# A change to a kernel

A Trainium2 kernel in Tile. Each change is traced through the code before it is run; then its result is given, and at the end why.

## The inputs

From the reference program:

~~~python
D_MODEL = 1024
BATCH = 1
SEQ = 512
DEPTH = 2
GRID_W = 64
CTX_LEN = 256
BRANCH = 256
MIX_WIDTH = 4 * BRANCH
CONV_K = 3
ATT_HEADS = 4
ATT_KV_HEADS = 2
HEAD_DIM = 64
ROPE_THETA = 10000.0
Q_BLOCK = 128
HG_HEADS = 4
HG_DK = BRANCH // HG_HEADS
HG_DV = BRANCH // HG_HEADS
HG_CHUNK = 64
FN_GROUPS = 4
FN_DIM = BRANCH // FN_GROUPS
EPS = 1e-6
IN_SPLITS = (256, 256, 256, 256,
             256, 128, 128, 256,
             256, 256, 256, 256, 256,
             256, 256)
IN_COLS = 3584
DEPTH_2 = 1
MEM_LEN = 256
ATTN_HEADS = 8
ATTN_KV_HEADS = 2
ATTN_HEAD_DIM = 64
ATTN_GROUP = ATTN_HEADS // ATTN_KV_HEADS
WINDOW = 128
ATTN_BLOCK = 128
DN_HEADS = 4
DN_HEAD_K = 128
DN_HEAD_V = 128
DN_CONV = 5
DN_CHUNK = 64
N_DIRS = 2
CROSS_HEADS = 4
CROSS_HEAD_DIM = D_MODEL // CROSS_HEADS
D_FF = -(-8 * D_MODEL // (3 * 256)) * 256
ATTN_WIDTH = ATTN_HEADS * ATTN_HEAD_DIM
DN_WIDTH = DN_HEADS * DN_HEAD_V
MIX_WIDTH_2 = ATTN_WIDTH + DN_WIDTH
_drawn_inputs = setup_inputs
def setup_inputs(seed=0):
    out = dict(first_inputs(seed))
    for name, value in second_inputs(seed + 1).items():
        if name != "x":
            out[name + "_2"] = value
    return out
def setup_inputs(seed=0):
    import zlib
    import numpy as np
    out = dict(_drawn_inputs(seed))
    spreads = {}
    factors = {'ctx': 6.41,
     'q_norm_g': 8.0,
     'k_norm_g': 8.0,
     'hgrn_lb': 4.22,
     'hgrn_norm_g': 2.711,
     'g_dn_out_2': 4.08,
     'attn_sink_2': 41.129,
     'g_mix_post_2': 3.407,
     'g_cross_pre_2': 4.478,
     'g_mem_2': 2.889,
     'g_cross_post_2': 12.92,
     'g_ffn_pre_2': 10.842,
     'g_ffn_post_2': 22.671}
    for name, (base, spread) in spreads.items():
        noise = np.random.default_rng([zlib.crc32(name.encode()), seed]).standard_normal(out[name].shape)
        drawn = base * np.exp(spread * noise) if base else spread * noise
        out[name] = __import__('jax').numpy.asarray(drawn.astype(out[name].dtype))
    for name, factor in factors.items():
        out[name] = (out[name] * factor).astype(out[name].dtype)
    return out
~~~

## The kernel

This version passes the check below. Parts that the changes do not touch are left out, as marked.

~~~python
from contextlib import ExitStack
from itertools import chain
import numpy as np
import concourse.bass as bass
import concourse.tile as tile
from concourse import mybir
F32 = mybir.dt.float32
F32R = mybir.dt.float32r
BF16 = mybir.dt.bfloat16
I32 = mybir.dt.int32
AF = mybir.ActivationFunctionType
ALU = mybir.AluOpType
# ... lines 13 to 16 left out
S = 512
CTX = 256
T = S + CTX
# ... lines 20 to 57 left out
        same = (s // (2 * h)) == (u // (2 * h))
        mk[lv, 0] = same & (s % (2 * h) < h) & (u % (2 * h) >= h)
        mk[lv, 1] = same & (s % (2 * h) >= h) & (u % (2 * h) < h)
    same = (s // 8) == (u // 8)
# ... lines 62 to 98 left out
class Slots:
    def __init__(self, **places):
        self.places = places
    def tile(self, shape, dt, tag, **kw):
        return self.places[tag].pop(0)()
class K:
    order = ((0, 1), (2, 3))
    korder = (4, 5, 6, 7, 0, 1, 2, 3)
    def __init__(self, tc, I, out, dbg=None):
        self.tc, self.nc, self.I, self.out = tc, tc.nc, I, out
        self.dbg = dbg or (lambda name, ap: None)
        self.pool_lo = False
    def build(self):
        tc = self.tc
        with ExitStack() as es:
            self.cst = es.enter_context(tc.tile_pool(name="cst", bufs=1))
            self.wp = es.enter_context(tc.tile_pool(name="wp", bufs=2))
            self.dr = es.enter_context(tc.tile_pool(name="dr", bufs=1, space=DRAM))
            self.wbufs = 2
            self.xp = es.enter_context(tc.tile_pool(name="xp", bufs=8))
            self.hd = [self.dr.tile([T, D], F32, tag=f"hd{l}", name=f"hd{l}") for l in range(1)]
            self.xd = [self.dr.tile([S, D], F32, tag=f"xd{k}", name=f"xd{k}") for k in range(3)]
            self.ps = es.enter_context(tc.tile_pool(name="ps", bufs=2, space=PSUM, reuse_waits="tile"))
            self.part1()
            with tc.tile_pool(name="ps2", bufs=2, space=PSUM, reuse_waits="tile") as self.ps_s:
                self.part2()
    def psum(self, tag, shape, name=None):
        w = int(np.prod(shape[1:]))
        full, bufs = (1024, self.scbufs) if tag == "sc" else (512, 2)
        t = (self.ps if tag in ("mm", "tr") else self.ps_s).tile([128, full], F32, tag=tag, name=name or tag, bufs=bufs)
        v = t[: shape[0], :w]
        if len(shape) == 3:
            v = v.rearrange("p (a b) -> p a b", b=shape[2])
        elif len(shape) == 4:
            v = v.rearrange("p (a b c) -> p a b c", b=shape[2], c=shape[3])
        elif len(shape) == 5:
            v = v.rearrange("p (a b c d) -> p a b c d", b=shape[2], c=shape[3], d=shape[4])
        return v
    def mm3(self, out, ah, al, bh, bl, start, stop):
        mm = self.nc.tensor.matmul
        mm(out, ah, bh, start=start, stop=False)
        mm(out, ah, bl, start=False, stop=False)
        mm(out, al, bh, start=False, stop=stop)
    def split(self, src, hi, lo, eng=None):
        self.nc.scalar.activation(hi, src, AF.Copy)
        (eng or self.nc.vector).tensor_tensor(lo, src, hi.bitcast(F32), ALU.subtract)
    def load_early(self):
        nc, cst, I = self.nc, self.cst, self.I
# ... lines 147 to 151 left out
        cps = self.psum("sm", [128, 128])
# ... lines 153 to 177 left out
    def load_late(self, tp):
        nc, cst, I = self.nc, self.cst, self.I
# ... lines 180 to 185 left out
        cps = self.psum("sm", [128, 128])
# ... lines 187 to 202 left out
        t = self.wp.tile([128, kk, cols], F32, tag="raw", name="raw", bufs=2)
# ... lines 204 to 215 left out
    def wsplit(self, raw_view):
# ... lines 217 to 220 left out
        for k0 in range(0, shp[1], per):
            n = min(per, shp[1] - k0)
            src = raw_view[:, k0:k0 + n]
            hi, lo = (self.wp.tile([128, 512], F32R, tag=t, name=t, bufs=2 * self.wbufs)[:, :n * cols] for t in ("wh", "wl"))
# ... lines 225 to 240 left out
        tr = self.psum("tr", [128, 4, 128])
# ... lines 242 to 280 left out
        for _ in side:
# ... lines 282 to 284 left out
    def mod_rest(self):
        nc, w = self.nc, self.I["w_mod"]
        self.gd_ = [self.dr.tile([2, 1024], F32, tag=f"gate{l}", name=f"gate{l}") for l in range(2)]
        def gates(l):
            acc = self.mp.tile([128, 512], F32, tag="macc", name="macc", bufs=2)
            self.mod_rows(acc, l, 2048, 2)
            for k2 in range(4):
                raw = self.wp.tile([128, 2, 1024], F32, tag="raw", name="raw", bufs=2)
# ... lines 293 to 308 left out
        acc = self.mp.tile([128, 512], F32, tag="macc", name="macc", bufs=2)
        for k in range(8):
            raw = self.wp.tile([128, 2048], F32, tag="raw", name="raw", bufs=2)
# ... lines 312 to 325 left out
    def rowscale(self, h, pool):
        nc = self.nc
        junk = pool.tile([128, 1024], F32, tag="junk", name="junk", bufs=1)
        st = pool.tile([128, 2], F32, tag="st", name="st", bufs=4)
        nc.scalar.activation(junk, h, AF.Square, accum_out=st[:, 0:1])
# ... lines 331 to 347 left out
                t = pool.tile([128, w], F32, tag="xt", name="xt", bufs=3)
# ... lines 349 to 359 left out
        ps = [self.psum(t, [128, 512], "gl") for t in tags]
# ... lines 361 to 376 left out
    def unit_cp(self, srcs, perm=False):
        raw = self.wraw(srcs, 8, 256)
        if not perm:
            return [self.wsplit(raw[:, :, 128 * j:128 * j + 128]) for j in range(2)]
        rv = raw.rearrange("p k (h g d) -> p k g h d", h=2, g=2)
        return [self.wsplit(rv[:, :, g]) for g in range(2)]
# ... lines 383 to 386 left out
    def part1(self):
        tc, nc, I = self.tc, self.nc, self.I
        with ExitStack() as es:
            self.mp = es.enter_context(tc.tile_pool(name="mp", bufs=1))
# ... lines 391 to 403 left out
        nc, I = self.nc, self.I
        A, B = self.mod_first(sp, self.start_ctx(sp))
        self.xh, self.xl = self.xt_tiles(True)
# ... lines 407 to 414 left out
    def start_ctx(self, sp):
        nc, I = self.nc, self.I
        self.xc = sp.tile([128, 8, CTX], F32, tag="xc", name="xc", bufs=1)
        xs = []
        for i in range(2):
            h = sp.tile([128, 1024], F32, tag="h", name="h", bufs=6)
            nc.sync.dma_start(h, I["ctx"][0, 128 * i:128 * i + 128, :])
            xs.append(h)
        yield
        for h in xs:
            self.rowscale(h, sp)
        for k in range(8):
            tr = self.psum(("mm", "tr")[k % 2], [128, 256])
# ... lines 428 to 433 left out
            yield
    def layer(self, l):
        tc, nc, I = self.tc, self.nc, self.I
# ... lines 437 to 440 left out
        with self.psum_pool(), tc.tile_pool(name="hg", bufs=2, reuse_waits="tile") as hp:
            self.hgrn(l, w_in, need, hp)
        n = T if need else S
        with tc.tile_pool(name="yh", bufs=1, reuse_waits="tile") as self.yhp:
            with self.psum_pool(2), tc.tile_pool(name="at", bufs=2, reuse_waits="tile") as ap:
                self.attention(l, w_in, need, ap)
                early = [self.split_y(self.yhp, k, n) for k in self.korder[:3]]
                if l:
                    self.mkp = ap
                    for _ in range(4):
                        next(self.mem)
            with self.psum_pool(), tc.tile_pool(name="ow", bufs=2, reuse_waits="tile") as op:
                self.out_proj(l, need, early, op)
    def split_z(self, z, pr):
        zh, zl = zip(*z)
# ... lines 456 to 462 stand in the diff
        lo = self.mp.tile([128, T], F32R, tag="y", name="yl", bufs=9)
        self.split(self.y[k][:, :n], h, lo[:, :n], self.nc.gpsimd if k % 3 == 2 else None)
        return h, lo
    def gemm_rows(self, ps, yh, yl, wu, i, h, start, stop):
        sl = slice(128 * i, 128 * i + 128)
        for k in range(4):
            self.mm3(ps, yh[4 * h + k][:, sl], yl[4 * h + k][:, sl], *wu[k], start and k == 0, stop and k == 3)
# ... lines 470 to 472 left out
        raw = self.wp.tile([128, 4, 512], F32, tag="raw", name="raw", bufs=2)
# ... lines 474 to 480 left out
    def out_proj(self, l, need, early, op):
        nc, I = self.nc, self.I
        gd = self.gd_[l]
        ys = early + [self.split_y(op, k, T if need else S) for k in self.korder[len(early):]]
        yh, yl = zip(*ys)
        gt = []
        for s in range(2 if need else 1):
            g = op.tile([128, 1024], F32, tag="gt", name="gt")
            nc.sync.dma_start(g, gd[s:s + 1, :].to_broadcast([128, 1024]))
            gt.append(g)
# ... lines 491 to 493 left out
        xh, xl = self.xt_tiles(need)
        units = iter([(c, hf) for _ in range(2) for c in range(2) for hf in range(2)])
        split = lambda: self.wsplit(self.out_raw(l, *u)) if (u := next(units, None)) else None
        w = split()
        for grp in (((4, 5), (0, 1)), ((2, 3),)) if need else (((0, 1),), ((2, 3),)):
            hs, ss = {}, {}
            order = [i for pr in grp for i in pr]
            for i in order:
                h = op.tile([128, 1024], F32, tag="hn", name="hn", bufs=4)
                if l:
                    src = self.hd[0][128 * i:128 * i + 128, :]
                else:
                    src = I["ctx"][0, 128 * (i - 4):128 * (i - 4) + 128, :] if i >= 4 else I["x"][0, 128 * i:128 * i + 128, :]
                nc.sync.dma_start(h, src)
                hs[i] = h
                ss[i] = op.tile([128, 8], F32, tag="ss", name="ss", bufs=6)
# ... lines 510 to 548 left out
        self.xh, self.xl = xh, xl
    def memkv(self, mk):
        nc, I = self.nc, self.I
# ... lines 552 to 554 left out
        for i in range(2):
# ... lines 556 to 558 left out
            for j in range(2):
                junk = mk.tile([128, 512], F32, tag="fd", name="junk", bufs=2)
# ... lines 561 to 567 left out
        self.kd = self.dr.tile([128, 8, 256], F32, tag="kd", name="kd")
        self.vd = self.dr.tile([128, 2, 1024], F32, tag="vd", name="vd")
        w = I["w_ckv_2"][0]
        for j2 in range(4):
# ... lines 572 to 592 left out
        raw = self.wraw([(0, src)], 8, 256)
# ... lines 594 to 602 left out
    def hgrn(self, l, w_in, need, hp):
# ... lines 604 to 611 left out
        qs = [None, None]
# ... lines 613 to 662 left out
    def hgrn_pair(self, l, j, kk, lf, q, ivt, need, nt, hp):
# ... lines 664 to 675 left out
        for d in range(2):
            St = hp.tile([128, 64, 24], F32, tag="S", name="S")
# ... lines 678 to 681 left out
            for (c0, n) in ((512, 256), (0, 512)):
# ... lines 683 to 743 left out
                kd = hp.tile([128, 512], F32, tag="Kd", name="Kd", bufs=1)[:, :n]
# ... lines 745 to 805 left out
        on = big[:, :768].rearrange("p (i h v) -> p i h v", i=6, h=2)
        for p in range(2):
            ov = o[:, p, :64 * nt]
            sq = big[:, 768 + 384 * p:1152 + 384 * p].rearrange("p (i v) -> p i v", v=64)[:, :nt]
# ... lines 810 to 824 left out
    def gate(self, tiles, w, need, perm=False):
# ... lines 826 to 830 left out
    def attention(self, l, w_in, need, ap):
# ... lines 832 to 835 left out
        for i, ps in self.tp_panel(w_in[:, 1280:1536]):
            nc.scalar.activation(kv[:, i, :], ps, AF.Copy)
        self.fill()
        sq = ap.tile([128, 6, 128], F32, tag="aq2", name="ksq", bufs=2)
# ... lines 840 to 846 left out
        q = [ap.tile([128, T], F32, tag="PT", name="aq", bufs=3) for _ in range(2)]
# ... lines 848 to 850 left out
        for g in range(2):
            q2.append(ap.tile([128, T], F32, tag="aq2", name="aq2"))
# ... lines 853 to 855 left out
            if g == 0:
                kT = ap.tile([128, T], F32, tag="P", name="kT", bufs=2)
# ... lines 858 to 878 left out
        kh, qs = [], {}
# ... lines 880 to 887 left out
                t = ap.tile([128, 128 * nq], F32R, tag="qs", name="qs", bufs=4)
# ... lines 889 to 897 left out
        for i in ((4, 5) if need else ()) + (0, 1, 2, 3):
            k0, nk = (0, 6) if i < 4 else (4, 2)
            for g in range(2):
                PTs = []
                for h in range(2):
                    hs = slice(64 * h, 64 * h + 64)
                    s_ = self.psum("sc", [128, 1024])
                    for c0 in range(0, 128 * nk, 512):
                        n = min(512, 128 * nk - c0)
                        ks = slice(128 * k0 + c0, 128 * k0 + c0 + n)
# ... lines 908 to 915 left out
                    P = ap.tile([128, T], F32, tag="P", name="P", bufs=2)
# ... lines 917 to 919 left out
                    PT = ap.tile([128, T], F32, tag="PT", name="PT", bufs=3)
# ... lines 921 to 938 left out
        for _ in other:
            pass
    def fourier_tabs(self, need, ap):
        nc, I = self.nc, self.I
# ... lines 943 to 953 left out
        nc, I = self.nc, self.I
# ... lines 955 to 1028 left out
    def part2(self):
        tc, nc, I = self.tc, self.nc, self.I
        with tc.tile_pool(name="mk", bufs=1, reuse_waits="tile") as mk:
# ... lines 1032 to 1035 left out
        with tc.tile_pool(name="yq", bufs=1, reuse_waits="tile") as self.ypool:
            self.order = ((1, 2), (0, 3))
            self.mix(self.ypool)
        with tc.tile_pool(name="co", bufs=8, reuse_waits="tile") as co:
            yh = [co.tile([128, S], F32R, tag="oh", name="oh") for _ in range(8)]
            yl = [co.tile([128, S], F32R, tag="ol", name="ol") for _ in range(8)]
            with tc.tile_pool(name="ca", bufs=2, reuse_waits="tile") as cp:
# ... lines 1043 to 1045 left out
            with tc.tile_pool(name="o3", bufs=2, reuse_waits="tile") as op:
# ... lines 1047 to 1060 left out
        raw = self.wp.tile([128, 4, 512], F32, tag="raw", name="raw", bufs=2)
# ... lines 1062 to 1067 left out
    def pair_gemm(self, ys, rawf, halves, alone=False):
        units = iter([(c, hf) for _ in self.order for c in range(2) for hf in halves])
        split = lambda: self.wsplit(rawf(*u)) if (u := next(units, None)) else None
# ... lines 1071 to 1079 left out
    def rows_gemm(self, prods, gain, xi, xo, gpre, op):
        nc = self.nc
        g = op.tile([128, 1024], F32, tag="pg", name="pg", bufs=1)
        nc.sync.dma_start(g, gain.to_broadcast([128, 1024]))
        self.xh, self.xl = self.xt_tiles()
        gp = ROWS[gpre]
        for pr in self.order:
# ... lines 1087 to 1093 left out
            for c in range(2):
                ps = next(prods)
                cs = slice(512 * c, 512 * c + 512)
                for i in pr:
                    junk = op.tile([128, 512], F32, tag="junk", name="junk", bufs=2)
                    nc.scalar.activation(junk, ps[i], AF.Square, accum_out=st[i][:, c:c + 1])
# ... lines 1100 to 1102 left out
            self.to_xT([xin[i] for i in pr], pr, self.xh, self.xl, self.col[:, gp:gp + 8], None, op)
# ... lines 1104 to 1112 left out
    def cp512(self, w):
        p = self.psum("mm", [128, 512])
        for k in range(8):
            self.mm3(p, *w[k], self.xh[k], self.xl[k], k == 0, k == 7)
        return p
# ... lines 1118 to 1128 stand in the diff
        self.next_unit = next_unit
        self.y = [yp.tile([128, S], F32, tag="y", name="y", bufs=9) for k in range(8)]
        with tc.tile_pool(name="wa", bufs=2, reuse_waits="tile") as wa, \
                tc.tile_pool(name="dn", bufs=1, reuse_waits="tile") as dp:
            raw = self.wraw([(0, w[:, 640:768]), (128, w[:, 2816:2832])], 8, 144)
            u = self.wsplit(raw)
            V = wa.tile([128, 4, 128], F32, tag="V", name="V", bufs=1)
            ab = dp.tile([128, 16, 4], F32, tag="ab", name="ab")
            for i in range(4):
                ps = self.psum("mm", [128, 144])
                sl = slice(128 * i, 128 * i + 128)
                for k in range(8):
                    self.mm3(ps, self.xh[k][:, sl], self.xl[k][:, sl], *u[k], k == 0, k == 7)
                if i == 3:
                    next_unit()
                nc.scalar.activation(V[:, i, :], ps[:, 0:128], AF.Copy)
                nc.vector.tensor_copy(ab[:, :, i], ps[:, 128:144])
            self.dn_gates(ab, dp)
            self.glb = dp.tile([128, 32], F32, tag="glb", name="glb")
            Ds = {(h, d): self.decay_rows(h, d) for h in range(4) for d in range(2)}
# ... lines 1149 to 1158 stand in the diff
            p = self.cp512(u)
            next_unit()
            nc.scalar.activation(ak, p, AF.Copy)
# ... lines 1162 to 1192 stand in the diff
    def mix_out(self, wa, dp):
        z = dp.tile([128, 8, 2, 256], F32R, tag="LT", name="z", bufs=1)
        ys = [self.split_z([(z[:, k, 0], z[:, k, 1]) for k in range(8)], self.order[0])]
        prods = self.pair_gemm(ys, self.mix_raw, (1, 0), True)
        first = [next(prods) for _ in range(2)]
        z = [dp.tile([128, 2, 256], F32R, tag=f"cp{g}{h}", name="z") for g in range(2) for h in range(4)]
        ys.append(self.split_z([(t[:, 0], t[:, 1]) for t in z], self.order[1]))
        new = lambda pool, tag, n: lambda: pool.tile([128, n], F32, tag=tag, name="ro", bufs=1)
        parts = {}
        def part(tag, j, n):
            def f():
                if tag not in parts:
# ... lines 1205 to 1215 stand in the diff
                p = self.psum("mm", [128, 512])
                for k in range(8):
# ... lines 1218 to 1228 stand in the diff
        pi_ = dp.tile([128, S, 2], I32, tag="LT", name="pos", bufs=1)
        p32 = I["positions_2"].bitcast(I32)
        nc.scalar.dma_start(pi_.rearrange("p s t -> p (s t)"), p32.to_broadcast([128, 2 * S]))
        a = wa.tile([128, S], F32, tag="rt", name="ra", bufs=2)
        n = wa.tile([128, S], F32, tag="rt", name="rn", bufs=2)
# ... lines 1234 to 1239 left out
        for _ in range(4):
# ... lines 1241 to 1246 left out
        nc.scalar.activation(self.rp2[:, 1], a, AF.Sin, scale=self.invf[:, 1:2])
# ... lines 1248 to 1250 left out
        nc.scalar.activation(self.rp2[:, 0], a, AF.Sin)
    def rotate(self, x, wa):
        nc = self.nc
        t = wa.tile([128, S], F32, tag="rt", name="rt", bufs=2)
        for a in range(4):
            b = a ^ 1
            nc.scalar.dma_start(t[32 * a:32 * a + 32], x[32 * b:32 * b + 32])
        nc.vector.tensor_tensor(t, t, self.rp2[:, 1], ALU.mult)
        nc.vector.tensor_tensor(x, x, self.rp2[:, 0], ALU.mult)
        nc.vector.tensor_tensor(x, x, t, ALU.add)
    def window_split(self, aq, ak):
        nc = self.nc
        half = [slice(0, 64), slice(64, 128)]
        kx = [self.xp.tile([128, S], F32R, tag="xl", name="kx") for _ in range(3)]
        qx = {}
        for n in range(2):
            a, b = half[n], half[1 - n]
            nc.scalar.activation(kx[n][a], ak[a], AF.Copy)
            nc.vector.tensor_copy(kx[n][b], kx[n][a].bitcast(F32))
            nc.vector.tensor_tensor(kx[2][a], ak[a], kx[n][a].bitcast(F32), ALU.subtract)
        for g in range(4):
            for n in range(2):
                a, b = half[n], half[1 - n]
                qx[g, n] = t = self.xp.tile([128, S], F32R, tag="xh", name="qx")
                nc.scalar.activation(t[a], aq[g][a], AF.Copy)
                nc.vector.tensor_tensor(t[b], aq[g][a], t[a].bitcast(F32), ALU.subtract)
        return qx, kx
    def window(self, qx, kx, V, wa):
        nc = self.nc
        nsk = wa.tile([128, 8], F32, tag="nsk", name="nsk", bufs=1)
        nc.vector.tensor_scalar(nsk, self.bc[:, 16:24], -1.0, None, ALU.mult)
        for i in (1, 2, 0, 3):
            b0, b1 = max(0, i - 1), min(3, i + 1)
            nk = b1 - b0 + 1
            for g in range(4):
                PTs = []
                for n in range(2):
                    hs = slice(64 * n, 64 * n + 64)
                    hd = 4 * n + g
                    s_ = self.psum("s", [128, 128 * nk])
                    masks = [(0, 0)] * (b0 < i) + [(nk - 1, 1)] * (b1 > i)
                    qi = qx[g, n][:, 128 * i:128 * i + 128]
                    ks = slice(128 * b0, 128 * b0 + 128 * nk)
                    nc.tensor.matmul(s_, qi, kx[n][:, ks], start=True, stop=False)
                    nc.tensor.matmul(s_, qi[hs], kx[2][hs, ks], start=False, stop=not masks)
                    for mi, (kb, m) in enumerate(masks):
                        nc.tensor.matmul(s_[:, 128 * kb:128 * kb + 128], self.identb, self.wmask[:, m],
                                         start=False, stop=mi == len(masks) - 1)
                    st = wa.tile([128, 8], F32, tag="st", name="st", bufs=8)
                    nc.vector.tensor_reduce(st[:, 0:1], s_, AX.X, ALU.max)
                    nc.vector.tensor_scalar(st[:, 1:2], st[:, 0:1], -0.125, nsk[:, hd:hd + 1], ALU.mult, ALU.min)
                    P = wa.tile([128, 512], F32, tag="aq", name="P", bufs=4)[:, :128 * nk]
                    nc.scalar.activation(P, s_, AF.Exp, scale=0.125, bias=st[:, 1:2], accum_out=st[:, 2:3])
                    nc.scalar.activation(st[:, 3:4], self.bc[:, 16 + hd:17 + hd], AF.Exp, bias=st[:, 1:2])
                    nc.vector.tensor_tensor(st[:, 4:5], st[:, 2:3], st[:, 3:4], ALU.add)
                    nc.vector.reciprocal(st[:, 5:6], st[:, 4:5])
                    nc.vector.tensor_scalar(P, P, st[:, 5:6], None, ALU.mult)
                    tr = self.psum("tr", [128, 128 * nk])
                    for ii in range(nk):
                        nc.tensor.transpose(tr[:, 128 * ii:128 * ii + 128], P[:, 128 * ii:128 * ii + 128], self.ident)
                    PT = wa.tile([128, 384], F32, tag="PT", name="PT", bufs=4)[:, :128 * nk]
                    nc.scalar.activation(PT, tr, AF.Copy)
                    PTs.append(PT)
                o = self.psum("tr", [128, 128])
                for n in range(2):
                    hs = slice(64 * n, 64 * n + 64)
                    for kb in range(nk):
                        nc.tensor.matmul(o[hs], V[:, b0 + kb, hs], PTs[n][:, 128 * kb:128 * kb + 128],
                                         start=(kb == 0), stop=(kb == nk - 1))
                nc.scalar.activation(self.y[g][:, 128 * i:128 * i + 128], o, AF.Copy)
                yield
    def dn_gates(self, ab, dp):
# ... lines 1323 to 1351 left out
        tr = self.psum("sm", [32, 128])
        nc.tensor.transpose(tr, self.gc, self.ident)
        gr = dp.tile([32, 128], F32, tag="gr", name="gr")
        nc.vector.tensor_copy(gr, tr)
# ... lines 1356 to 1372 stand in the diff
                    pad = dp.tile([128, 516], F32, tag="pad", name="pad", bufs=2)
                    nc.gpsimd.memset(pad[:, 0:2], 0.0)
                    nc.gpsimd.memset(pad[:, 514:516], 0.0)
                    ps = self.cp512(u)
# ... lines 1377 to 1383 stand in the diff
                            nc.scalar.activation(acc, ps, AF.Copy, scale=cw)
                        else:
                            nc.vector.scalar_tensor_tensor(acc, pad[:, t:t + 512], cw, acc, ALU.mult, ALU.add)
                    if grp == 2:
                        x = acc
                    else:
                        x = dp.tile([128, S], F32, tag=f"cp{grp}{h}", name="cp")
                    nc.scalar.activation(x, acc, AF.Silu)
                    if grp:
# ... lines 1393 to 1406 stand in the diff
                        nc.gpsimd.tensor_tensor(self.ri[:, hs], e, half, ALU.pow)
                        nc.vector.reciprocal(e, e)
                        nc.vector.tensor_tensor(self.bs[:, :, hs], e[:, None].to_broadcast([128, 2, 4]),
                                                self.beta.rearrange("p (d e) -> p d e", d=2)[:, :, hs], ALU.mult)
                    elif grp == 2:
# ... lines 1412 to 1418 stand in the diff
                            nc.tensor.matmul(sp[:, i:i + 1], sq[:, 128 * i:128 * i + 128], self.tri[:, 0, 127:128],
# ... lines 1420 to 1429 stand in the diff
        r0 = 16 * d + 4 * h
        for j, t in enumerate(gb):
            nc.sync.dma_start(t, self.gd[r0 + 2 * j:r0 + 2 * j + 2, :].rearrange("i t -> (i t)")[None, :].to_broadcast([128, 256]))
        return gb
    def decay(self, h, d, gb):
# ... lines 1435 to 1438 left out
        for j, t in enumerate(gb):
# ... lines 1440 to 1444 left out
    def dn_lower(self, k, Ds, dp):
# ... lines 1446 to 1453 left out
        for h in range(4):
            LT = LTa[:, :, 4 * h:4 * h + 4]
# ... lines 1456 to 1459 left out
            for d in range(2):
                self.decay(h, d, Ds[h, d])
                for i in range(4):
                    nc.vector.scalar_tensor_tensor(LT[:, d, i], G[:, i], self.bs[:, d, 4 * h + i:4 * h + i + 1], Ds[h, d][i // 2][:, 128 * (i % 2):128 * (i % 2) + 128],
                                                   ALU.mult, ALU.mult)
            l1 = l1s[:, h]
            for a in range(4):
                qs = slice(32 * a, 32 * a + 32)
# ... lines 1468 to 1471 left out
        U = dp.tile([128, 1056], F32, tag="M64", name="U")
        nc.sync.dma_start(U[:, :1024], blocks(ud))
        nc.vector.memset(U[:, 0:1024:33], 1.0)
        V = U.rearrange("p (b r) -> p b r", r=528)[:, :, :512].rearrange("p b (s t) -> p b s t", t=32)
# ... lines 1476 to 1493 left out
        C = dp.tile([128, 2, 16, 32], F32, tag="M64", name="C")
# ... lines 1495 to 1507 left out
    def dn_solve(self, q, k, kT, vT, MTa, AT, dp):
# ... lines 1509 to 1519 left out
        o = dp.tile([128, 2, S], F32, tag="M6", name="o")
        o = [o[:, 0], o[:, 1], dp.tile([128, S], F32, tag="X2", name="o2"), self.ypool.tile([128, S], F32, tag="y", name="o3", bufs=9)]
        o = [t.rearrange("p (h v) -> p h v", h=4) for t in o]
        Sd = dp.tile([128, 2, 4, 128], F32, tag="M64", name="S")
        Sd = [Sd[:, d] for d in range(2)]
        done = set()
        for c in range(4):
            st = []
            for d in range(2):
                i = c if d == 0 else 3 - c
                st.append((d, i, slice(128 * i, 128 * i + 128), lambda t, h, o=16 * d + i: t[:, o + 4 * h:o + 4 * h + 1]))
            r0 = [[vT[h][:, i] for h in range(4)] for d, i, sl, col in st]
            if c:
                P1s = []
                for d, i, sl, col in st:
# ... lines 1535 to 1537 left out
                    P1s.append(P1)
                for d, i, sl, col in st:
                    rt = dp.tile([128, 4, 128], F32, tag="pad", name="r0", bufs=2)
                    for h in range(4):
                        nc.vector.scalar_tensor_tensor(rt[:, h], P1s[d][:, h], col(nE, h), vT[h][:, i], ALU.mult, ALU.add)
                    r0[d] = [rt[:, h] for h in range(4)]
                yield
# ... lines 1545 to 1551 stand in the diff
                P2 = self.psum("sm", [128, 4, 128])
                for h in range(4):
                    nc.tensor.matmul(P2[:, h], MT[d, h][:, i], r0[d][h], start=True, stop=True)
# ... lines 1555 to 1557 left out
                vns.append(vn)
            yield
            P3s = []
            if c:
                for d, i, sl, col in st:
                    P3 = self.psum("mm", [128, 4, 128])
                    for h in range(4):
                        nc.tensor.matmul(P3[:, h], q[h][:, sl], Sd[d][:, h], start=True, stop=True)
                    P3s.append(P3)
            if c < 3:
# ... lines 1568 to 1575 left out
                yield
            for d, i, sl, col in st:
# ... lines 1578 to 1584 left out
                P4 = self.psum("mm", [128, 4, 128])
# ... lines 1586 to 1593 left out
                done.add(i)
                yield
    def dn_out(self, o, i, dp):
# ... lines 1597 to 1603 stand in the diff
        nc.vector.tensor_tensor(st[:, 0], st[:, 0], st[:, 1], ALU.mult)
        self.rpow(st[:, 2], st[:, 0], 1.0 / 128, EPS, 4)
        nc.vector.tensor_tensor(st[:, 2], st[:, 2], rq, ALU.mult)
        nc.vector.tensor_tensor(o, o, st[:, 2, :, None].to_broadcast([128, 4, 128]), ALU.mult)
        tr = self.psum("sm", [128, 4, 128])
# ... lines 1609 to 1613 left out
    def dn_inverse(self, LT, C, dp):
# ... lines 1615 to 1617 left out
        mm = nc.tensor.matmul
        M0 = dp.tile([128, S], F32, tag="pad", name="M0", bufs=2).rearrange("p (u t) -> p u t", t=32)
# ... lines 1620 to 1629 left out
        px, p1, p2 = (self.psum("sm", [128, 16, 32]) for _ in range(3))
        for d, b, f, s in fs:
            for u in range(16):
                mm(px[qd[s], u], LT[qd[f], d, u, qd[s]], Mb(d)[qd[f], u], start=True, stop=True)
        yield
        X = dp.tile([128, 512], F32, tag="X2", name="X").rearrange("p (u t) -> p u t", t=32)
        nc.scalar.activation(X, px, AF.Copy)
        for d, b, f, s in fs:
            if b == d:
                for u in range(16):
                    mm(p1[qd[s], u], Mt(d, s, u), X[qd[s], u], start=True, stop=True)
        yield
        for d, b, f, s in fs:
            for u in range(16):
                mm(p2[qd[f], u], X[qd[s], u], Mt(d, s, u), start=True, stop=True)
# ... lines 1645 to 1649 left out
        yield
        X2 = dp.tile([128, 16, 64], F32, tag="M64", name="X2")
        for g in range(2):
            us = range(8 * g, 8 * g + 8)
            px = self.psum("sm", [128, 8, 64])
            for d in range(2):
                for u in us:
                    mm(px[half[1 - d], u - 8 * g], LT[half[d], d, u, half[1 - d]], M64[half[d], u], start=True, stop=True)
            nc.scalar.activation(X2[:, 8 * g:8 * g + 8], px, AF.Copy)
            yield
        for g in range(2):
            us = range(8 * g, 8 * g + 8)
            py = self.psum("sm", [128, 8, 64])
            for d in range(2):
                for u in us:
                    mm(py[half[d], u - 8 * g], X2[half[1 - d], u], LT[half[1 - d], d, u, half[1 - d]], start=True, stop=True)
                nc.vector.tensor_scalar(LT[half[d], d, 8 * g:8 * g + 8, half[1 - d]], py[half[d]], -1.0, None, ALU.mult)
            yield
# ... lines 1668 to 1690 stand in the diff
                P = cp.tile([128, 256], F32, tag="P", name="P", bufs=3)
                nc.scalar.activation(P, s_, AF.Exp, scale=0.0625, bias=st[:, 1:2], accum_out=st[:, 2:3])
                nc.vector.reciprocal(st[:, 3:4], st[:, 2:3])
                nc.vector.tensor_scalar(P, P, st[:, 3:4], None, ALU.mult)
# ... lines 1695 to 1705 stand in the diff
        F = I["w_down_2"].shape[1]
        nf = F // 128
        wg, wd = I["w_gate_up_2"][0], I["w_down_2"][0]
        with tc.tile_pool(name="fa", bufs=1, reuse_waits="tile") as fa:
            ah = [fa.tile([128, S], F32R, tag=f"ah{j}", name="ah") for j in range(nf)]
            al = [fa.tile([128, S], F32R, tag=f"al{j}", name="al") for j in range(nf)]
            with tc.tile_pool(name="ft", bufs=2, reuse_waits="tile") as ft:
                for j in range(nf):
                    us = self.unit_cp([(0, wg[:, 128 * j:128 * j + 128]), (128, wg[:, F + 128 * j:F + 128 * j + 128])])
                    pg, pu = self.lat_gemm(us, ("mm", "mm")) if j == 0 else map(self.cp512, us)
                    t = ft.tile([128, S], F32, tag="t", name="t")
                    nc.scalar.activation(t, pg, AF.Silu)
# ... lines 1718 to 1720 left out
            with tc.tile_pool(name="fo", bufs=1, reuse_waits="tile") as fo:
                rows, xin = ([[t.bitcast(F32) for t in ts[2 * i:2 * i + 2]] for i in range(4)] for ts in self.xt_tiles())
                st = [fo.tile([128, 8], F32, tag="pst", name="pst", bufs=4) for _ in range(4)]
# ... lines 1724 to 1726 left out
                g = fo.tile([128, 1024], F32, tag="pg", name="pg", bufs=1)
                nc.sync.dma_start(g, I["g_ffn_post_2"].to_broadcast([128, 1024]))
                for c in range(2):
                    cs = slice(512 * c, 512 * c + 512)
                    ps = [self.psum(("mm", "s", "tr", "sm")[2 * c + i // 2], [128, 512]) for i in range(4)]
                    for k0 in range(0, nf, 4):
# ... lines 1733 to 1735 left out
                        for i in range(4):
                            sl = slice(128 * i, 128 * i + 128)
                            for k in range(kk):
                                self.mm3(ps[i], ah[k0 + k][:, sl], al[k0 + k][:, sl], *u[k],
                                         k0 + k == 0, k0 + k == nf - 1)
                    for i in range(4):
                        junk = fo.tile([128, 512], F32, tag="junk", name="junk", bufs=1)
                        nc.scalar.activation(junk, ps[i], AF.Square, accum_out=st[i][:, c:c + 1])
                        nc.vector.tensor_tensor(rows[i][c], ps[i], g[:, cs], ALU.mult)
                for i in range(4):
                    s_ = st[i]
# ... lines 1747 to 1790 left out
~~~

## The check

Each version is built for the chip and then run in the instruction-level simulator with its race detector on. The run must end, and the outputs must be finite and agree with the reference within bounds. A version can fail by a data race, a semaphore race, a deadlock, NaN or inf, wrong values, a read of memory that it has not written, or a refusal by the build. The simulator fills memory that was never written with NaN and refuses most reads of bytes that still belong to an earlier tile. Tile gives a tile its slot at its first write; tiles of one tag take their slots in the order in which the code first writes them, while other ready work may be reordered; a deadlock over slots is found when the kernel is built. The race detector takes semaphore waits and drains, with what follows from them, as order. Queue order serves between TensorE's matmuls and transposes, except in the row-tile case below; on another engine it does not order a compute instruction's write after an earlier compute instruction's read, whatever the distance. It also counts as data races, when nothing orders them, two engines on one PSUM bank and 32-partition quadrant, reads included; two matmuls from different row tiles of one tiling mode into one bank and quadrant; and two Pool instructions in which different Q7 cores both read or both write the same 16 partitions, the cores being counted from each operand's start partition. A wait on an engine's compute instruction covers its earlier compute instructions. Most reads of SBUF or PSUM bytes last written under another tensor's name are refused, padding included.

## Change 1, to the kernel above

~~~diff
--- before.py
+++ after.py
@@ -456,7 +456,7 @@
         for k in (4, 5, 6, 7, 0, 1, 2, 3):
             src = pair(self.y[k], pr)
             v = (lambda t: t) if len(src.shape) == 2 else (lambda t: t.rearrange("p (a c) -> p a c", c=128))
-            self.split(src, v(zh[k]), v(zl[k]))
+            self.split(src, v(zh[k]), v(zl[k]), self.nc.gpsimd if k % 2 else None)
         return zh, zl
     def split_y(self, pool, k, n):
         h = pool.tile([128, n], F32R, tag="yh", name="yh", bufs=8 - 3 if pool is not self.yhp else 3)
@@ -1118,11 +1118,10 @@
     def mix(self, yp):
         tc, nc, I = self.tc, self.nc, self.I
         w = I["w_in_2"][0]
-        units = iter([lambda c=c: self.unit_cp([(0, w[:, c:c + 256])]) for c in range(1280, 2304, 256)]
-                     + [lambda c=c: self.unit_cp([(0, w[:, c:c + 256])]) for c in (768, 1024)]
+        units = iter([lambda c=c: self.unit_cp([(0, w[:, c:c + 256])]) for c in (1280, 2304, 1536, 1792, 2048, 768, 1024)]
                      + [lambda: [self.wsplit(self.wraw([(0, w[:, 512:640])], 8, 128))]]
                      + [lambda c=c: self.unit_cp([(0, w[:, c:c + 128]), (128, w[:, c + 256:c + 384])], True) for c in (0, 128)]
-                     + [lambda c=c: self.unit_cp([(0, w[:, c:c + 256])]) for c in (2304, 2560)])
+                     + [lambda: self.unit_cp([(0, w[:, 2560:2816])])])
         self.ahead = []
         def next_unit():
             self.ahead.append(next(units, lambda: None)())
@@ -1149,10 +1148,17 @@
             self.rope2(wa, dp)
             ss = dp.tile([128, 2, 16], F32, tag="ss", name="ss")
             self.pool_lo = True
-            k, kT = self.dn_proj(1, ss, dp)
+            gates = self.dn_out_gates()
+            k, kT = [], dp.tile([128, 4, 4, 128], F32, tag="tp1", name="tp")
+            for _ in self.dn_proj(1, k, kT, ss, dp):
+                for _ in range(4 if len(k) == 2 else 0):
+                    next(gates)
             cv = self.dn_lower(k, Ds, dp)
-            _, vT = self.dn_proj(2, ss, dp)
-            dq, _ = self.dn_proj(0, ss, dp)
+            dq, vT = [], []
+            for _ in self.dn_proj(2, None, vT, ss, dp):
+                pass
+            for _ in self.dn_proj(0, dq, None, ss, dp):
+                pass
             side = self.dn_qk(dq, k, Ds)
             u, = self.ahead.pop()
             ak = wa.tile([128, S], F32, tag="ak", name="ak", bufs=1)
@@ -1162,31 +1168,30 @@
             self.rotate(ak, wa)
             next(side)
             aq = []
-            for g2 in range(2):
-                for u in self.ahead.pop():
-                    q = wa.tile([128, S], F32, tag="aq", name="aq", bufs=4)
-                    p = self.cp512(u)
-                    if len(aq) % 2:
-                        next_unit()
-                    nc.scalar.activation(q, p, AF.Copy)
-                    self.rotate(q, wa)
-                    aq.append(q)
-                    next(side, None)
-            gates = self.dn_out_gates()
-            for n, _ in zip((2, 2, 2, 2, 0, 0, 0, 0), self.dn_inverse(*cv, dp)):
+            qs = self.window_q(aq, wa)
+            for _ in range(3):
+                next(qs)
+                next(qs)
+                next(side, None)
+            for _ in side:
+                pass
+            for n, _ in zip((1,1,0,0,0,0,0,0), self.dn_inverse(*cv, dp)):
                 for _ in range(n):
+                    next(qs, None)
+            for _ in qs:
+                pass
+            self.pool_lo = False
+            solve = self.dn_solve(dq, k, kT, vT, cv[0], Ds, dp)
+            for _ in range(0):
+                next(solve)
+            win = iter(())
+            for n, _ in enumerate(solve):
+                for _ in range(2 if n in (0,1,) else 0):
                     next(gates, None)
-            solve = self.dn_solve(dq, k, kT, vT, cv[0], Ds, dp)
-            for _ in range(4):
-                next(gates, None)
-                next(solve)
-            for _ in gates:
-                pass
-            win = self.window(*self.window_split(aq, ak), V, wa)
-            for _ in range(0):
-                next(win)
-            for _ in solve:
-                next(win, None)
+                if n == 1:
+                    win = self.window(*self.window_split(aq, ak), V, wa)
+                for _ in range(1 if n < 12 else 1):
+                    next(win, None)
             for _ in win:
                 pass
             self.mix_out(wa, dp)
@@ -1205,11 +1210,26 @@
                     parts[tag] = dp.tile([128, n, 1024], F32, tag=tag, name="ro", bufs=1)
                 return parts[tag][:, j]
             return f
-        op = Slots(pg=[new(wa, "rp2", 1024)], junk=[lambda: dp.tile([128, 512], F32, tag="acc", name="junk", bufs=2)] * 8,
+        op = Slots(pg=[new(wa, "rp2", 1024)], junk=[lambda: dp.tile([128, 512], F32, tag="acc", name="junk", bufs=3)] * 8,
                    rows=[new(dp, "M64", 1024), new(dp, "M6", 1024), part("LT", 0, 4), part("LT", 1, 4)],
                    px=[part("tp1", 0, 2), part("tp1", 1, 2), part("LT", 2, 4), part("LT", 3, 4)],
                    pst=[lambda: dp.tile([128, 8], F32, tag="pst", name="pst", bufs=4)] * 4)
         self.rows_gemm(chain(first, prods), self.I["g_mix_post_2"], 0, 1, "g_cross_pre_2", op)
+    def window_q(self, aq, wa):
+        for g2 in range(2):
+            for n, u in enumerate(self.ahead.pop()):
+                q = wa.tile([128, S], F32, tag="aq", name="aq", bufs=4)
+                p = self.psum("mm", [128, 512])
+                for k in range(8):
+                    self.mm3(p, *u[k], self.xh[k], self.xl[k], k == 0, k == 7)
+                    if k == 3:
+                        yield
+                if n:
+                    self.next_unit()
+                self.nc.scalar.activation(q, p, AF.Copy)
+                self.rotate(q, wa)
+                aq.append(q)
+                yield
     def dn_out_gates(self):
         for h2 in range(2):
             for hh, u in enumerate(self.ahead.pop()):
@@ -1218,11 +1238,10 @@
                     self.mm3(p, *u[k], self.xh[k], self.xl[k], k == 0, k == 7)
                     if k % 4 == 4 - 1 and k < 7:
                         yield
-                if hh and not h2:
+                if hh:
                     self.next_unit()
                 self.nc.scalar.activation(self.y[4 + 2 * h2 + hh], p, AF.Silu)
                 yield
-        self.pool_lo = False
     def rope2(self, wa, dp):
         nc, I = self.nc, self.I
         self.rp2 = wa.tile([128, 2, S], F32, tag="rp2", name="rp2", bufs=1)
@@ -1356,17 +1375,15 @@
         self.gd = self.dr.tile([32, 128], F32, tag="gd", name="gd")
         nc.sync.dma_start(self.gd, gr)
         self.dbg("gc", self.gc)
-    def dn_proj(self, grp, ss, dp):
-        nc = self.nc
-        cps, tps = [], []
+    def dn_proj(self, grp, cps, tps, ss, dp):
+        nc = self.nc
         if grp == 1:
             self.ri = dp.tile([128, 16], F32, tag="ri", name="ri")
             self.bs = dp.tile([128, 2, 16], F32, tag="bs", name="bs")
-            xts = dp.tile([128, 4, 4, 128], F32, tag="tp1", name="tp")
             half = dp.tile([128, 4], F32, tag="half", name="half")
             nc.vector.memset(half, 0.5)
-        if True:
-            for h2 in range(2):
+        for h2 in range(2):
+            if True:
                 for hh, u in enumerate(self.ahead.pop()):
                     h = 2 * h2 + hh
                     a = 4 * grp + h
@@ -1377,7 +1394,7 @@
                     if hh:
                         self.next_unit()
                     nc.scalar.activation(pad[:, 2:514], ps, AF.Copy)
-                    acc = dp.tile([128, S], F32, tag="acc", name="acc", bufs=2)
+                    acc = dp.tile([128, S], F32, tag="acc", name="acc", bufs=3)
                     for t in (2, 0, 1, 3, 4):
                         cw = self.col2[:, 12 * t + a:12 * t + a + 1]
                         if t == 2:
@@ -1393,14 +1410,13 @@
                         tr = self.psum("sm", [128, 4, 128])
                         for i in range(4):
                             nc.tensor.transpose(tr[:, i], x[:, 128 * i:128 * i + 128], self.ident)
-                        xt = xts[:, h] if grp == 1 else dp.tile([128, 4, 128], F32, tag=f"tp{grp}{h}", name="tp")
+                        xt = tps[:, h] if grp == 1 else dp.tile([128, 4, 128], F32, tag=f"tp{grp}{h}", name="tp")
                     if grp == 1:
                         nc.vector.tensor_copy(xt, tr)
-                        sq = dp.tile([128, 4, 128], F32, tag="acc", name="sq", bufs=2)
+                        sq = dp.tile([128, 4, 128], F32, tag="acc", name="sq", bufs=3)
                         nc.scalar.activation(sq, tr, AF.Square)
                         nc.vector.tensor_reduce(ss[:, 0, 4 * h:4 * h + 4], sq, AX.X, ALU.add)
                         cps.append(x)
-                        tps = xts
                         hs = slice(4 * h, 4 * h + 4)
                         e = dp.tile([128, 4], F32, tag="sse", name="sse", bufs=2)
                         nc.vector.tensor_scalar(e, ss[:, 0, hs], EPS, None, ALU.add)
@@ -1412,7 +1428,7 @@
                         nc.vector.tensor_tensor(xt, tr, self.ri[:, 4 * h:4 * h + 4, None].to_broadcast([128, 4, 128]), ALU.mult)
                         tps.append(xt)
                     else:
-                        sq = dp.tile([128, S], F32, tag="acc", name="sq", bufs=2)
+                        sq = dp.tile([128, S], F32, tag="acc", name="sq", bufs=3)
                         nc.scalar.activation(sq, x, AF.Square)
                         sp = self.psum("sm", [128, 4])
                         for i in range(4):
@@ -1420,10 +1436,10 @@
                                              start=True, stop=True)
                         nc.vector.tensor_copy(ss[:, 1, 4 * h:4 * h + 4], sp)
                         cps.append(x)
+            yield
         if grp == 0:
             self.rq = dp.tile([128, 16], F32, tag="rq", name="rq")
             self.rpow(self.rq, ss[:, 1], 128.0, 128.0 * EPS, 16)
-        return cps, tps
     def decay_rows(self, h, d):
         nc = self.nc
         gb = [self.xp.tile([128, CTX], F32, tag=("ch", "cl")[d], name="gb") for _ in range(2)]
@@ -1545,7 +1561,7 @@
             vns, vss = [], []
             if c < 3:
                 for d, i, sl, col in st:
-                    ks = dp.tile([128, 4, 128], F32, tag="acc", name="ks", bufs=2)
+                    ks = dp.tile([128, 4, 128], F32, tag="acc", name="ks", bufs=3)
                     nc.gpsimd.tensor_tensor(ks, kT[:, :, i], es[:, 16 * d + i:16 * d + 16:4][:, :, None].to_broadcast([128, 4, 128]), ALU.mult)
                     vss.append(ks)
             for d, i, sl, col in st:
@@ -1597,7 +1613,7 @@
         nc = self.nc
         rq = self.rq[:, i::4]
         st = dp.tile([128, 3, 4], F32, tag="dst", name="dst", bufs=2)
-        sq = dp.tile([128, 4, 128], F32, tag="acc", name="sq", bufs=2)
+        sq = dp.tile([128, 4, 128], F32, tag="acc", name="sq", bufs=3)
         nc.scalar.activation(sq, o, AF.Square)
         nc.vector.tensor_reduce(st[:, 0], sq, AX.X, ALU.add)
         nc.vector.tensor_tensor(st[:, 1], rq, rq, ALU.mult)
@@ -1668,23 +1684,29 @@
     def cross(self, cp, yh, yl):
         nc, I = self.nc, self.I
         w = I["w_cq_2"][0]
-        Kc = cp.tile([128, 8, 256], F32, tag="Kc", name="Kc", bufs=1)
         Vc = cp.tile([128, 2, 1024], F32, tag="Vc", name="Vc", bufs=1)
-        nc.scalar.dma_start(Kc, self.kd)
         nc.scalar.dma_start(Vc, self.vd)
-        q = []
+        both = lambda tag, n, bufs: [cp.tile([128, n], F32R, tag=tag + g, name=tag + g, bufs=bufs) for g in "hl"]
+        Ks, Vs, q = [], [], []
         for j2 in range(4):
             us = self.unit_cp([(0, w[:, 256 * j2:256 * j2 + 256])])
             for p in self.lat_gemm(us, ("mm", "mm")) if j2 == 0 else map(self.cp512, us):
-                t = cp.tile([128, S], F32, tag="q", name="q", bufs=8)
-                nc.scalar.activation(t, p, AF.Copy)
-                q.append(t)
+                q.append(both("q", S, 8))
+                self.split(p, *q[-1])
+            Kc = cp.tile([128, 2, 256], F32, tag="Kc", name="Kc", bufs=2)
+            nc.scalar.dma_start(Kc, self.kd[:, 2 * j2:2 * j2 + 2])
+            for c in range(2):
+                Ks.append(both("k", 256, 8))
+                self.split(Kc[:, c], *Ks[-1])
         for h in range(4):
-            PT = cp.tile([128, 2, 512], F32, tag="PT", name="PT", bufs=2)
+            for m in range(2):
+                Vs.append(both("v", 256, 4))
+                self.split(Vc[:, m, 256 * h:256 * h + 256], *Vs[-1])
+            PT = [cp.tile([128, 2, 512], F32R, tag="PT" + g, name="PT", bufs=2) for g in "hl"]
             for i in range(4):
                 s_ = self.psum("s", [128, 256])
                 for c in range(2):
-                    nc.tensor.matmul(s_, q[2 * h + c][:, 128 * i:128 * i + 128], Kc[:, 2 * h + c], start=(c == 0), stop=(c == 1))
+                    self.mm3(s_, *(t[:, 128 * i:128 * i + 128] for t in q[2 * h + c]), *Ks[2 * h + c], c == 0, c == 1)
                 st = cp.tile([128, 4], F32, tag="st", name="st", bufs=4)
                 nc.vector.tensor_reduce(st[:, 0:1], s_, AX.X, ALU.max)
                 nc.vector.tensor_scalar(st[:, 1:2], st[:, 0:1], -0.0625, None, ALU.mult)
@@ -1695,11 +1717,11 @@
                 tr = self.psum("tr", [128, 2, 128])
                 for m in range(2):
                     nc.tensor.transpose(tr[:, m], P[:, 128 * m:128 * m + 128], self.ident)
-                nc.vector.tensor_copy(PT[:, :, 128 * i:128 * i + 128], tr)
+                self.split(tr, *(t[:, :, 128 * i:128 * i + 128] for t in PT))
             for c in range(2):
                 o = self.psum("sm", [128, 512])
                 for m in range(2):
-                    nc.tensor.matmul(o, Vc[:, m, 256 * h + 128 * c:256 * h + 128 * c + 128], PT[:, m], start=(m == 0), stop=(m == 1))
+                    self.mm3(o, *(t[:, 128 * c:128 * c + 128] for t in Vs[2 * h + m]), *(t[:, m] for t in PT), m == 0, m == 1)
                 self.split(o, yh[2 * h + c], yl[2 * h + c])
     def ffn(self):
         tc, nc, I = self.tc, self.nc, self.I
~~~

### Trace

1. The diff, hunk by hunk.
   - `split_z`: for odd `k` the low-part subtraction moves to `nc.gpsimd`.
   - `units`: the column order becomes 1280, 2304, 1536, 1792, 2048, 768, 1024, 512, 0, 128, 2560.
   - `mix`: `dn_proj` becomes a generator, `gates` starts early, and `window_q` replaces the query loop. `pool_lo` is cleared before the solve, and `window_split` runs at solve trip `n == 1`.
   - `mix_out`, `dn_proj`, `dn_solve`, `dn_out`: tag `acc` goes from 2 to 3 slots.
   - `window_q`: new, on PSUM tag `mm`.
   - `dn_out_gates`: `next_unit` now also runs at `h2 = 1`.
   - `dn_proj`: the caller passes the lists and `kT`; there is a yield after each `h2`.
   - `cross`: q, K, V and PT become F32R pairs and feed `mm3`.

2. The unit stack. `self.ahead.pop()` takes the newest entry, so more than one pending entry would swap weights.
   - The V loop at `i == 3` pushes 1280.
   - `dn_proj(1)` with `h2=0` pops it and pushes 2304 at `hh=1`. At the yield `len(k) == 2`, so four `next(gates)` run.
   - The gates pop 2304. They yield at k=3 and at the end for each of two heads, which is four yields, and `hh=1` pushes 1536.
   - `dn_proj` with `h2=1` pops 1536 and pushes 1792; at that yield `len(k)` is 4, so no gate steps run.
   - Group 2 pops 1792 and 2048; group 0 pops 768 and 1024 and leaves 512.
   - `u, = self.ahead.pop()` gets the one-element 512 unit, and the following `next_unit()` pushes 0.
   - `window_q` pops 0, pushes 128, pops 128, pushes 2560. The second half of the gates pops 2560.
   - The last `next_unit` finds the iterator empty and appends `None` through `next(units, lambda: None)()`. `mix_out` draws from its own `units` in `pair_gemm`. One entry at most is pending at each pop, so every weight meets its consumer.

3. Can the weight slots deadlock? A 256-column unit takes two `wsplit` calls of two tiles each, so four `wh` and four `wl`, against `2 * self.wbufs` slots (four at the printed value). Each `next_unit` stands after the last `mm3` of the second half: `if hh:` in the gates, `if n:` in `window_q`. The earlier tiles' readers are all ahead of the new writes, so the slots do come free.

4. Is `dn_proj` complete as a generator? Group 1 writes `tps[:, h]`, which is `kT`; `[128, 4, 4, 128]` is the old `xts` shape and tag. Group 2 receives `cps=None` and never appends to it; group 0 receives `tps=None` and skips `if grp:`. The `for` loops run each generator to its end, so `self.rpow(self.rq, ...)` after the last yield executes. `self.ri`, `self.bs` and `half` are created on the first `next`, before `dn_lower`.

5. `window_q` by hand. Three trips take two `next(qs)` each, finishing aq 0, 1, 2; none leaves an accumulation open while `side` runs. The fourth opens its bank at inverse step 1 (k=0..3), and inverse step 2 finishes it. It holds one of two `mm` slots, and the printed inverse uses `sm`. `for _ in qs` then exhausts the generator. The zip tuple still has eight entries; the printed inverse has seven yields, and one more in the unprinted lines would still be covered, as the code after an eighth yield would be empty.

6. Do the gates finish before `xh` is overwritten and before `dn_out` reads them? Trip n=0 takes two gate steps (hh=0 complete), and n=1 takes two (hh=1 complete, including its `Silu`). Only after them, within n=1, does `window_split` allocate eight `xh` and three `xl` tiles. So the gate matmuls that read `self.xh` precede the replacement, and Tile holds the new writes for those reads. Solve yields in c=0 number four: after `vns`, inside `c < 3`, and one per direction. The first tile finished in both directions is at c=2, so y[4..7] are written long before their gating.

7. Window against solve. The window uses PSUM `s` and `tr`, the solve uses `sm` and `mm`, and each tag has two banks. `P` reuses tag `aq` after `window_split` has read all four queries. Solve yields total 4+5+5+4 = 18 and the window has 16; the window starts at n=1, and `for _ in win` takes any remainder. At c=0 the branch `if c:` around P3 is skipped, so no P3 pair holds `mm` while the gates need it.

8. Gpsimd in `split_z`. Source `self.y[k]`, `hi` and `lo` are all SBUF, so the PSUM ban of the Trainium skill's PSUM page does not bite. All operands start at partition 0, so each core keeps its own 16 partitions. `hi` is written by ScalarE and tracked by Tile. For pair (0, 3) the access is strided in the free dimension only. `split_y` already issues this instruction form.

9. `cross` operands. `mm3(s_, qh, ql, kh, kl, c == 0, c == 1)`: the first product starts, and only the last of c=1 stops; six matmuls go to one bank with one start. For the output, `Vs[2*h+m]` sits at the index appended in head h. `vh`/`vl` have four slots, two heads' worth; head 2 waits for head 0's matmuls, which depend on nothing later. `kh`/`kl` and `qh`/`ql` have eight slots for eight tiles each.
   `Kc` piece j2 covers `kd[:, 2*j2:2*j2+2]`, so `Ks` index 2*j2+c matches the old index 2h+c.

10. `split(tr, ...)` and `split(p, ...)`: VectorE takes one PSUM input and one SBUF input, within the skill's one-PSUM-input limit. ScalarE and VectorE both read that bank; could they collide? The subtraction reads `hi`, which ScalarE's copy writes, so it waits for that copy. Both halves of PT are fully written before `PT[:, m]` is read, as i covers 0..3. The value lost is only the low-by-low product, far smaller than the operands' fp32 scale.

11. Space. The mix grows by 2 KiB (`acc`). The cross pool becomes Vc 8192, q 32768, Kc 4096, k 16384, v 8192, PT 16384, P 3072, st 128: 89216 bytes, from roughly 43 KiB. With `co` at 32768 that is 121984 live. The printed mix pools come to: y 18432, wa 26912 and dn about 69800, so about 115000 before the small and unprinted tiles. The two phases are of like size over the same `cst`, `wp` and `xp`. The contents of `cst` and several dn tiles are left out, so the total cannot be formed and the sum convicts nothing.

12. Are all `acc` users consistent? Every printed one (`acc`, both `sq`, `ks`, `dn_out`, `junk`) says 3. More slots only loosen waiting.

13. Weighing. No printed line gives a wrong unit, an unwritten read or a slot cycle. The riskiest new access is `window_split` overwriting `xh` at n=1, closed by the four gate steps placed before it with `2 if n in (0,1,)`. The residual doubt is SBUF room in the cross phase. The forecast is a pass.

Verdict before the run: it passes the check (chance of passing: 80 in 100).

### Result

The version passed the check.

## Why change 1 passed

A near version deadlocked:

~~~text
DeadlockException: Deadlock detected!
Tile ro_13215 (needed by I-13216, InstDMACopy from kernel.py::1090) is waiting for a slot of tag 'tp1' of pool 'dn' (bufs=1); all of that tag's slots are held by tp_10241.
Tile kx_11762 (needed by I-11765, InstActivation from kernel.py::1288) is waiting for a slot of tag 'xl' of pool 'xp' (bufs=8); all of that tag's slots are held by xl_9124, xl_9125, xl_9126, xl_9127, xl_9128, xl_9129, xl_9130, xl_9131.
Tile qx_11771 (needed by I-11772, InstActivation from kernel.py::1295) is waiting for a slot of tag 'xh' of pool 'xp' (bufs=8); all of that tag's slots are held by xh_9116, xh_9117, xh_9118, xh_9119, xh_9120, xh_9121, xh_9122, xh_9123.
[cut]
~~~

From that version to this one (the hunks that bear on the fault; 3 others are left out):

~~~diff
--- before.py
+++ after.py
@@ -1185,13 +1185,12 @@
             for _ in range(0):
                 next(solve)
-            win = self.window(*self.window_split(aq, ak), V, wa)
-            for _ in range(0):
-                next(win)
+            win = iter(())
             for n, _ in enumerate(solve):
-                if n >= 0 and n % 2 == 0:
+                for _ in range(2 if n in (0,1,) else 0):
                     next(gates, None)
-                next(win, None)
-            for _ in gates:
-                pass
+                if n == 1:
+                    win = self.window(*self.window_split(aq, ak), V, wa)
+                for _ in range(1 if n < 12 else 1):
+                    next(win, None)
             for _ in win:
                 pass
~~~

The easiest place to break is the turnover of `self.xh`. `window_split` takes `xh` and `xl` slots that the old tiles keep until the last gate matmul has read them. Here `for _ in range(2 if n in (0,1,) else 0)` finishes the four remaining gate steps, and only then does `if n == 1` call `window_split`. No gate work waits on the window.

The near version split first and ran one gate step at each even `n`. Its message shows `kx_11762` and `qx_11771` waiting on eight `xl` and eight `xh` tiles.

The rest of the ring is likely; the message is cut. The rule is the build's: tiles of one tag are first written in code order. Window trips first write `y[0]` at n=0, before the gates first write `y[6]` at n=2; the solve's `o3`, also tag `y`, comes after both. So the gate `Silu` and `o3` wait for the window, and they can keep both `mm` banks. The last gate's matmuls then get no bank, and `xh` stays held. `tp_10241` (`tp1`) still held agrees with an unfinished solve.

In this version `y[6]` and `y[7]` are first written before any window output, which opens the ring inferred above. Only this hunk is printed; the three others are left out.

On a chip. No chip run of this version is shown, and a pass in the simulator leaves that open.

The trace in hindsight. The forecast was right. Step 6 decided it: four gate steps at n=0 and n=1 precede `window_split`, and step 13 names that line. Recounted: 18 solve yields, 16 window yields, seven printed inverse yields, 89216 bytes in the cross pool and 121984 with `co`. Steps 6 and 7 are incomplete: they follow `xh` and the PSUM tags but never the first-write order of tag `y`, which window, gates and `o3` share and which likely closed the near version's ring. Step 11's doubt about room in the cross phase is settled by the pass; its total rested on left-out tiles. Step 5 allowed for an unprinted inverse yield, and step 3 used the printed `wbufs`.

To carry over. When interleaved generators share tile tags, check that every last reader of a reused slot is issued before the new tiles, and list the first writes of each shared tag in code order across all the generators, looking for a ring through held PSUM banks.
